# A change to a kernel

A Trainium2 kernel in Tile for eight cores. Each change is traced through the code before it is run; then its result is given, and at the end why.

## The reference

~~~python
import math
import jax, jax.numpy as jnp
from jax import lax
import numpy as np
D_MODEL = 1024
BATCH = 1
SEQ = 512
DEPTH = 2
HEAD_DIM = 64
A_GROUPS = ((128, 1), (512, 4), (2048, 16))
A_HEADS_PER_GROUP = 4
A_HEADS = A_HEADS_PER_GROUP * len(A_GROUPS)
A_WIDTH = A_HEADS * HEAD_DIM
B_HEADS = D_MODEL // HEAD_DIM
B_WIDTH = B_HEADS * HEAD_DIM
N_A = DEPTH // 2
N_B = DEPTH - N_A
D_FF = 2816
CONV_W = 3
ROPE_DIM = HEAD_DIM // 4
ROPE_THETA = 500000.0
BLK = 128
EPS = 1e-6
NEG = -1e30
kernel_name = "yoco_dilated_fox_convffn_trunk"
def rms_norm(x, g):
    x32 = x.astype(jnp.float32)
    y = x32 * lax.rsqrt(jnp.mean(x32 * x32, axis=-1, keepdims=True) + EPS)
    return (y * g.astype(jnp.float32)).astype(x.dtype)
def rope_tables(T):
    pos = jnp.arange(T, dtype=jnp.float32)
    inv = ROPE_THETA ** (-jnp.arange(0, ROPE_DIM, 2, dtype=jnp.float32) / ROPE_DIM)
    ang = pos[:, None] * inv[None, :]
    return jnp.cos(ang), jnp.sin(ang)
def apply_rope(t, cos, sin):
    half = ROPE_DIM // 2
    c = cos[None, :, None, :].astype(t.dtype)
    s = sin[None, :, None, :].astype(t.dtype)
    x1 = t[..., :half]
    x2 = t[..., half:ROPE_DIM]
    return jnp.concatenate([x1 * c - x2 * s, x2 * c + x1 * s, t[..., ROPE_DIM:]], axis=-1)
def banded_attention(q, k, v, n_back):
    N, L, H, D = q.shape
    nb = L // BLK
    qb = q.reshape(N, nb, BLK, H, D)
    kb = k.reshape(N, nb, BLK, H, D)
    vb = v.reshape(N, nb, BLK, H, D)
    def with_prev(t):
        prev = jnp.pad(t[:, :-1], ((0, 0), (1, 0), (0, 0), (0, 0), (0, 0)))
        return jnp.concatenate([prev, t], axis=2)
    kc, vc = with_prev(kb), with_prev(vb)
    s = jnp.einsum('nbqhd,nbkhd->nbhqk', qb, kc).astype(jnp.float32) * (D ** -0.5)
    rel = (jnp.arange(BLK)[:, None] + BLK) - jnp.arange(2 * BLK)[None, :]
    band = (rel >= 0) & (rel <= n_back)
    has_prev = (jnp.arange(nb)[:, None, None] > 0) | (jnp.arange(2 * BLK)[None, None, :] >= BLK)
    mask = band[None] & has_prev
    s = jnp.where(mask[None, :, None], s, NEG)
    m = jnp.max(s, axis=-1, keepdims=True)
    p = jnp.exp(s - m)
    l = jnp.sum(p, axis=-1, keepdims=True)
    o = jnp.einsum('nbhqk,nbkhd->nbqhd', (p / l).astype(v.dtype), vc)
    lse = (m + jnp.log(l))[..., 0]
    return o.reshape(N, L, H, D), lse.transpose(0, 1, 3, 2).reshape(N, L, H)
def dilated_mixer(xn, w_qkv, w_o, cos, sin):
    B, T, _ = xn.shape
    qkv = xn @ w_qkv
    q, k, v = jnp.split(qkv, 3, axis=-1)
    q = apply_rope(q.reshape(B, T, A_HEADS, HEAD_DIM), cos, sin)
    k = apply_rope(k.reshape(B, T, A_HEADS, HEAD_DIM), cos, sin)
    v = v.reshape(B, T, A_HEADS, HEAD_DIM)
    G = A_HEADS_PER_GROUP
    outs, lses = [], []
    for g, (window, r) in enumerate(A_GROUPS):
        L = T // r
        Lp = -(-L // BLK) * BLK
        def gather(t):
            t = t[:, :, g * G:(g + 1) * G].reshape(B, L, r, G, HEAD_DIM)
            t = t.transpose(0, 2, 1, 3, 4).reshape(B * r, L, G, HEAD_DIM)
            return jnp.pad(t, ((0, 0), (0, Lp - L), (0, 0), (0, 0)))
        o, lse = banded_attention(gather(q), gather(k), gather(v), window // r)
        o = o[:, :L].reshape(B, r, L, G, HEAD_DIM).transpose(0, 2, 1, 3, 4).reshape(B, T, G, HEAD_DIM)
        lse = lse[:, :L].reshape(B, r, L, G).transpose(0, 2, 1, 3).reshape(B, T, G)
        outs.append(o)
        lses.append(lse)
    alpha = jax.nn.softmax(jnp.stack(lses, axis=0), axis=0)
    o = jnp.concatenate([outs[g] * alpha[g][..., None].astype(outs[g].dtype)
                         for g in range(len(A_GROUPS))], axis=2)
    return o.reshape(B, T, A_WIDTH) @ w_o
def fox_mixer(xn, w_q, w_o, k, v, c):
    B, T, _ = xn.shape
    q = (xn @ w_q).reshape(B, T, B_HEADS, HEAD_DIM)
    c_t = c.transpose(0, 2, 1)
    scale = HEAD_DIM ** -0.5
    outs = []
    for i in range(T // BLK):
        q0, q1 = i * BLK, (i + 1) * BLK
        s = jnp.einsum('bqhd,bkhd->bhqk', q[:, q0:q1], k[:, :q1]).astype(jnp.float32) * scale
        s = s + (c_t[:, :, q0:q1, None] - c_t[:, :, None, :q1])
        causal = jnp.arange(q0, q1)[:, None] >= jnp.arange(q1)[None, :]
        s = jnp.where(causal, s, NEG)
        p = jax.nn.softmax(s, axis=-1).astype(v.dtype)
        outs.append(jnp.einsum('bhqk,bkhd->bqhd', p, v[:, :q1]))
    o = jnp.concatenate(outs, axis=1)
    return o.reshape(B, T, B_WIDTH) @ w_o
def conv_ffn(xn, w_up, cw, cb, w_down):
    a = xn @ w_up
    T = a.shape[1]
    ap = jnp.pad(a, ((0, 0), (CONV_W - 1, 0), (0, 0)))
    a = sum(ap[:, j:j + T] * cw[j] for j in range(CONV_W)) + cb
    gate, val = jnp.split(a, 2, axis=-1)
    return (jax.nn.gelu(gate, approximate=True) * val) @ w_down
def setup_float32(seed: int = 0) -> dict:
    key = jax.random.key(0)
    ks = jax.random.split(key, 14)
    def nrm(k, shape, fan_in):
        return jax.random.normal(k, shape, jnp.float32) * fan_in ** -0.5
    return {
        "x": jax.random.normal(ks[0], (BATCH, SEQ, D_MODEL), jnp.float32),
        "norm_gains": 1.0 + 0.05 * jax.random.normal(ks[1], (DEPTH, 4, D_MODEL), jnp.float32),
        "w_qkv_a": nrm(ks[2], (N_A, D_MODEL, 3 * A_WIDTH), D_MODEL),
        "w_o_a": nrm(ks[3], (N_A, A_WIDTH, D_MODEL), A_WIDTH),
        "w_q_b": nrm(ks[4], (N_B, D_MODEL, B_WIDTH), D_MODEL),
        "w_o_b": nrm(ks[5], (N_B, B_WIDTH, D_MODEL), B_WIDTH),
        "kv_norm": 1.0 + 0.05 * jax.random.normal(ks[6], (D_MODEL,), jnp.float32),
        "w_kvf": nrm(ks[7], (D_MODEL, 2 * B_WIDTH + B_HEADS), D_MODEL),
        "b_f": 3.0 + 0.5 * jax.random.normal(ks[8], (B_HEADS,), jnp.float32),
        "w_up": nrm(ks[9], (DEPTH, D_MODEL, 2 * D_FF), D_MODEL),
        "conv_w": nrm(ks[10], (DEPTH, CONV_W, 2 * D_FF), CONV_W),
        "conv_b": 0.01 * jax.random.normal(ks[11], (DEPTH, 2 * D_FF), jnp.float32),
        "w_down": nrm(ks[12], (DEPTH, D_FF, D_MODEL), D_FF),
    }
def reference_float32(x, norm_gains, w_qkv_a, w_o_a, w_q_b, w_o_b, kv_norm, w_kvf, b_f,
              w_up, conv_w, conv_b, w_down):
    B, T, _ = x.shape
    cos, sin = rope_tables(T)
    h = x
    k_sh = v_sh = c_sh = None
    for l in range(DEPTH):
        g = norm_gains[l]
        if l < N_A:
            mix = dilated_mixer(rms_norm(h, g[0]), w_qkv_a[l], w_o_a[l], cos, sin)
        else:
            if l == N_A:
                kvf = rms_norm(h, kv_norm) @ w_kvf
                k_sh = kvf[..., :B_WIDTH].reshape(B, T, B_HEADS, HEAD_DIM)
                v_sh = kvf[..., B_WIDTH:2 * B_WIDTH].reshape(B, T, B_HEADS, HEAD_DIM)
                log_f = jax.nn.log_sigmoid((kvf[..., 2 * B_WIDTH:] + b_f).astype(jnp.float32))
                c_sh = jnp.cumsum(log_f, axis=1)
            j = l - N_A
            mix = fox_mixer(rms_norm(h, g[0]), w_q_b[j], w_o_b[j], k_sh, v_sh, c_sh)
        h = h + rms_norm(mix, g[1])
        f = conv_ffn(rms_norm(h, g[2]), w_up[l], conv_w[l], conv_b[l], w_down[l])
        h = h + rms_norm(f, g[3])
    return h
_drawn_inputs = setup_float32
def setup_float32(seed=0):
    import zlib
    import numpy as np
    out = dict(_drawn_inputs(seed))
    spreads = {}
    factors = {'conv_b': 4.734}
    for name, (base, spread) in spreads.items():
        noise = np.random.default_rng([zlib.crc32(name.encode()), seed]).standard_normal(out[name].shape)
        drawn = base * np.exp(spread * noise) if base else spread * noise
        out[name] = __import__('jax').numpy.asarray(drawn.astype(out[name].dtype))
    for name, factor in factors.items():
        out[name] = (out[name] * factor).astype(out[name].dtype)
    return out
def setup_inputs():
    return {k: jnp.asarray(v).astype(jnp.bfloat16) for k, v in setup_float32(0).items()}
def reference(**inputs):
    out = reference_float32(**{k: v.astype(jnp.float32) for k, v in inputs.items()})
    return jax.tree.map(lambda v: v.astype(jnp.bfloat16), out)
~~~

## The kernel

This version passes the check below. Parts that the changes do not touch are left out, as marked.

~~~python
import numpy as np
import ml_dtypes
from concourse import bass, mybir
BF = mybir.dt.bfloat16
F32 = mybir.dt.float32
ACT = mybir.ActivationFunctionType
ALU = mybir.AluOpType
AX = mybir.AxisListType
P = 128
T = 512
D = 1024
KC = 8
TOK = 64
FF = 352
EPS = 1e-6
NEG = -1e30
GROUPS = [list(range(8))]
SUBS = ((0, 128), (128, 128), (256, 96))
def input_shard_spec():
    return {}
def _tables():
    u = np.arange(P)
# ... lines 23 to 26 left out
    for par in range(2):
        res = residues[par]
        for e in range(2):
            tq = 4 * u[:, None] + res[e]
            for b in range(4):
                tk = 4 * u[None, :] + res[b]
                ok = (tq - tk >= 0) & (tq - tk <= 128)
                masks[par, :, e, b * P:(b + 1) * P] = np.where(ok, 0.0, NEG)
            tk = 4 * u[None, :] + res[e]
            causal = tq >= tk
            masks[par, :, e, 512:640] = np.where(causal, 0.0, NEG)
            same = (tq % 16) == (tk % 16)
            masks[par, :, e, 640:768] = np.where(causal & same, 0.0, NEG)
        for b in range(4):
            ang = (4 * u + res[b]).astype(np.float32)[:, None] * inv[None, :]
            c, s = np.cos(ang), np.sin(ang)
            rope[par, :, b, 0] = np.concatenate([c, c], -1)
# ... lines 44 to 51 left out
    consts[:, 256:640] = 1.0
    consts[:, 640:768] = np.where(u[None, :] > u[:, None], NEG, 0.0)
    bf = ml_dtypes.bfloat16
    return masks.reshape(2, P, 1536).astype(bf), rope.reshape(2, P, 128), consts.astype(bf), sel.astype(bf)
def kernel(tc, ins, outs):
# ... lines 57 to 67 left out
    with ExitStack() as st:
        wp = st.enter_context(tc.sbuf_pool(name="wp", bufs=1))
        ps = st.enter_context(tc.psum_pool(name="ps", bufs=1))
        def psum(name, dtype=F32, banks=1):
            n = (512 if dtype == F32 else 1024) * banks
            return ps.tile([P, n], dtype, tag=f"ps{banks}", name=name, bufs=4 if banks == 1 else 2)
        def after(ins, fn):
            with tc.issue_after(ins.ins):
                return fn()
        EXPSET, GELUSET = "natural_log_exp_and_others", "gelu_apprx_tanh_and_others"
        nc.scalar.preload_act_table_set(EXPSET)
        ET = mybir.EngineType
        def warm(dst, n, rhs=None):
            rhs = utri if rhs is None else rhs
            w = rhs.shape[-1]
            for _ in range(n):
                nc.tensor.matmul(dst[:, 0:w], ident, rhs, start=True, stop=True, skip_group_check=True)
        def sb(shape, dtype, name):
            return wp.tile(shape, dtype, name=name)
# ... lines 87 to 89 left out
        nc.scalar.dma_start(out=cst[:], in_=consts_d[:, :])
        ident = cst[:, 0:128]
        utri = cst[:, 128:640]
        cmask = cst[:, 640:768]
# ... lines 94 to 97 left out
        xt_in = [wp.tile([P, D], BF, tag=f"xt{i}", name=f"x{i}") for i in range(4)]
        wqkv = sb([P, KC, 9, 64], BF, "wqkv")
        wq_src = ins["w_qkv_a"][0].rearrange("(c p) (q j f) -> p c q j f", p=P, q=9, j=4)
        def load_x(i):
            pp = par if i < 2 else 1 - par
            nc.sync.dma_start(out=xt_in[i][:], in_=xv[:, i % 2, bass.ds(pp, 1), :].rearrange("u o d -> u (o d)"))
        load_x(0)
        load_x(1)
        rope = sb([P, 4, 2, 16], F32, "rope")
        load_x(2)
        load_x(3)
        for k in range(KC):
            nc.sync.dma_start(out=wqkv[:, k], in_=wq_src[:, k, :, bass.ds(j, 1), :].rearrange("p q o f -> p q (o f)"))
        nc.sync.dma_start(out=rope[:].rearrange("p a b c -> p (a b c)"), in_=rope_d[bass.ds(par, 1)].rearrange("o p f -> p (o f)"))
        mask0 = sb([P, 2, 768], BF, "mask0")
        nc.sync.dma_start(out=mask0[:].rearrange("p a b -> p (a b)"), in_=masks_d[bass.ds(par, 1)].rearrange("o p f -> p (o f)"))
        xown = sb([TOK, D], BF, "xown")
        nc.sync.dma_start(out=xown[:], in_=x[bass.ds(pid * TOK, TOK), :])
        woAB = wp.tile([P, 8, D], BF, tag="big", bufs=2, name="woAB")
        woA, woB = woAB[:, 0:4], woAB[:, 4:8]
        woa = ins["w_o_a"][0].rearrange("(g j f) d -> g f j d", g=3, j=4)
        nc.sync.dma_start(out=woA[0:64], in_=woa[0])
        nc.sync.dma_start(out=woA[64:128], in_=woa[1])
        nc.sync.dma_start(out=woB[0:64], in_=woa[2])
        cw_in = sb([16, FF], BF, "cw_in")
        nc.sync.dma_start(out=cw_in[0:12], in_=ins["conv_w"].rearrange("l j (h f) -> (l j h) f", h=2)[:, bass.ds(pid * FF, FF)])
        nc.sync.dma_start(out=cw_in[12:16], in_=ins["conv_b"].rearrange("l (h f) -> (l h) f", h=2)[:, bass.ds(pid * FF, FF)])
        dep_on = [None]
        def late_dma(**kw):
            d = nc.sync.dma_start(**kw)
            if dep_on[0] is not None:
                tc.add_manual_dep(d.ins, dep_on[0].ins.name, mybir.DependencyInfo(mybir.DependencyClass.Sync, mybir.DependencyReason.DATA), reason="defer")
            return d
        wup, wdn = [], []
        def load_ffn(l):
            w = sb([P, KC, 2, FF], BF, f"wup{l}")
            src = ins["w_up"][l].rearrange("(c p) (g f) -> p c g f", p=P, g=2)
            for k in range(0, KC, 4):
                for g in range(2):
                    late_dma(out=w[:, k:k + 4, g], in_=src[:, k:k + 4, g, bass.ds(pid * FF, FF)])
            d = sb([P, 3, D], BF, f"wdn{l}")
            for s, (o, n) in enumerate(SUBS):
                late_dma(out=d[0:n, s], in_=ins["w_down"][l][bass.ds(pid * FF + o, n), :])
            wup.append(w)
            wdn.append(d)
        load_ffn(0)
        wk = sb([P, KC, P], BF, "wk")
# ... lines 145 to 148 left out
        wob = wp.tile([P, 8, D], BF, tag="big", bufs=2, name="wob")
        def load_layer1():
            late_dma(out=sel[:], in_=sel_d[bass.ds(pid, 1)].rearrange("o p f -> p (o f)"))
            kvf = ins["w_kvf"].rearrange("(c p) f -> p c f", p=P)
            late_dma(out=wv[:], in_=kvf[:, :, bass.ds(pid * P + D, P)])
            late_dma(out=wf[:], in_=kvf[:, :, 2 * D:2 * D + 16])
            late_dma(out=wk[:], in_=kvf[:, :, bass.ds(pid * P, P)])
            late_dma(out=wq[:], in_=ins["w_q_b"][0].rearrange("(c p) f -> p c f", p=P)[:, :, bass.ds(pid * P, P)])
            late_dma(out=bfb[:], in_=ins["b_f"].rearrange("(o f) -> o f", o=1).to_broadcast([P, 16]))
            dep_on[0] = None
        def load_layer1_rest():
            late_dma(out=wob[:], in_=ins["w_o_b"][0].rearrange("(c p) f -> p c f", p=P))
            load_ffn(1)
        onesD = sb([P, P], BF, "onesD")
        nc.vector.memset(onesD[:], 1.0 / D)
        pg = psum("pg", BF)
        nc.tensor.transpose(pg[:, 0:72], gains_in[:], ident[0:72, 0:72])
        gt = sb([P, 72], F32, "gt")
        nc.vector.tensor_copy(gt[:], pg[:, 0:72])
        def gain(l, n, k):
            i = (l * 4 + n) * 8 + k
            return gt[:, i:i + 1]
        def gain_row(l, n):
            i = (l * 4 + n) * 8
            return gt[:, i:i + 8]
        for k in range(KC):
            nc.vector.tensor_scalar(wqkv[:, k], wqkv[:, k], gain(0, 0, k), None, ALU.mult)
        rstd0 = sb([P, 4], F32, "rstd0")
        epst = sb([P, 1], F32, "epst")
        nc.vector.memset(epst[:], EPS)
        ssq0 = sb([P, 4], F32, "ssq0")
        sqj = sb([P, D], BF, "sqj")
        xT = wp.tile([P, KC, 4, P], BF, tag="xTt", name="xT")
        for i in range(4):
            nc.scalar.activation(sqj[:], xt_in[i][:], ACT.Square, accum_out=ssq0[:, i:i + 1])
            nc.scalar.activation(rstd0[:, i:i + 1], ssq0[:, i:i + 1], ACT.Ln, bias=epst[:], scale=1.0 / D)
            nc.scalar.activation(rstd0[:, i:i + 1], rstd0[:, i:i + 1], ACT.Exp, scale=-0.5)
            pt = psum("pt", BF)
            for k in range(KC):
                nc.tensor.transpose(pt[:, k * P:(k + 1) * P], xt_in[i][:, k * P:(k + 1) * P], ident)
            nc.vector.tensor_copy(xT[:, 0:4, i, :], pt[:, 0:512].rearrange("p (k t) -> p k t", k=4))
            nc.scalar.copy(xT[:, 4:8, i, :], pt[:, 512:1024].rearrange("p (k t) -> p k t", k=4))
        qk = sb([P, 2, 6, 64], BF, "qk")
        ko = sb([P, 2, 64], BF, "ko")
        v = [sb([P, 3, 64], BF, f"v{i}") for i in range(2)] + [sb([P, 1, 64], BF, f"v{i}") for i in (2, 3)]
        QKT = sb([P, 2, 4, P], BF, "QKT")
        KO = sb([64, 256], BF, "KO")
        def rope_apply(eng, r, i0, ni, n, name):
            t1 = sb([P, n, 16], F32, f"t1_{name}")
            t2 = sb([P, n, 16], F32, f"t2_{name}")
            if ni == 1:
                def tab(a, b, c):
                    return rope[:, i0, a, b:c].unsqueeze(1).to_broadcast([P, n, c - b])
            else:
                def tab(a, b, c):
                    return rope[:, i0:i0 + ni, a, b:c]
            eng.tensor_tensor(t1[:], r, tab(0, 0, 16), ALU.mult)
            eng.tensor_tensor(t2[:, :, 0:8], r[:, :, 8:16], tab(1, 0, 8), ALU.mult)
            eng.tensor_tensor(t2[:, :, 8:16], r[:, :, 0:8], tab(1, 8, 16), ALU.mult)
            eng.tensor_tensor(r, t1[:], t2[:], ALU.add)
        pqs = [psum("pq", banks=2) for _ in range(2)] + [psum("pqo") for _ in range(2)]
        with tc.manual_schedule(engines={ET.PE}):
            for k in range(KC):
                for i in (2, 3, 0, 1):
                    if i < 2:
                        nc.tensor.matmul(pqs[i][:, 0:384], xT[:, k, i, :], wqkv[:, k, 0:6, :], start=(k == 0), stop=(k == KC - 1))
                        nc.tensor.matmul(pqs[i][:, 512:704], xT[:, k, i, :], wqkv[:, k, 6:9, :], start=(k == 0), stop=(k == KC - 1))
                    else:
                        nc.tensor.matmul(pqs[i][:, 0:128], xT[:, k, i, :], wqkv[:, k, 3:7:3, :], start=(k == 0), stop=(k == KC - 1))
        def softmax_probs(S, heads, width, tagn, ncol):
            nm = wp.tile([P, 2], F32, tag="nm", bufs=4, name=f"nm{tagn}")
            S3 = S.rearrange("p (h w) -> p h w", h=heads)
            nc.vector.reduce_max(nm[:, 0:heads], S3[:, :, 0:width], axis=AX.X)
            nc.vector.tensor_scalar(nm[:, 0:heads], nm[:, 0:heads], -0.125, None, ALU.mult)
            pe = wp.tile([P, 1024], BF, tag="pe", bufs=3, name=f"pe{tagn}")
            pe3 = pe[:, 0:heads * ncol].rearrange("p (h w) -> p h w", h=heads)
            L = wp.tile([P, 2], F32, tag="L", bufs=4, name=f"L{tagn}")
            last = None
            dgs = []
            for hd in range(heads):
                last = nc.scalar.activation(pe3[:, hd, 0:width], S3[:, hd, 0:width], ACT.Exp, bias=nm[:, hd:hd + 1],
                                            scale=0.125, accum_out=L[:, hd:hd + 1])
                nc.vector.reciprocal(L[:, hd:hd + 1], L[:, hd:hd + 1])
                dg = wp.tile([P, P], BF, tag="dg", bufs=6, name=f"dg{tagn}{hd}")
                nc.vector.tensor_scalar(dg[:], ident, L[:, hd:hd + 1], None, ALU.mult)
                dgs.append(dg)
            return pe3, dgs
        def transpose_probs(dst, pe2, dg, blocks, tagn, eng):
            pT = psum(f"pT{tagn}")
            for n, b in enumerate(blocks):
                nc.tensor.matmul(pT[:, n * P:(n + 1) * P], pe2[:, b * P:(b + 1) * P], dg[:], start=True, stop=True)
            nb = len(blocks)
            src = pT[:, 0:nb * P].rearrange("p (b q) -> p b q", b=nb)
            if eng == 0:
                nc.vector.tensor_copy(dst, src)
            else:
                nc.scalar.copy(dst, src)
        PT0 = wp.tile([P, 2, 6, P], BF, tag="G", bufs=1, name="PT0")
        SA = [sb([P, 8, 32], BF, "SA0"), sb([64, 8, 32], BF, "SA1")]
        RA = [sb([P, 8, 32], BF, "RA0"), sb([64, 8, 32], BF, "RA1")]
        with tc.manual_schedule(engines={ET.PE, ET.DVE, ET.Activation}):
            for i in (2, 3):
                nc.vector.tensor_scalar(ko[:, i - 2, :], pqs[i][:, 0:64], rstd0[:, i:i + 1], None, ALU.mult)
            for i in range(2):
                nc.scalar.activation(qk[:, i].rearrange("p a b -> p (a b)"), pqs[i][:, 0:384], ACT.Copy, scale=rstd0[:, i:i + 1])
            rope_apply(nc.gpsimd, ko[:, :, 0:16], 2, 2, 2, "o")
            for i in (2, 3):
                nc.scalar.activation(v[i][:, 0, :], pqs[i][:, 64:128], ACT.Copy, scale=rstd0[:, i:i + 1])
            pto = psum("pto", BF)
            for i in range(2):
                rope_apply(nc.vector, qk[:, i, :, 0:16], i, 1, 6, f"{i}")
                pt = psum("ptq", BF)
                warm(pqs[2], 2)
                nc.tensor.transpose(pt[:, 0:128], qk[:, i, 0:2, :].rearrange("p a b -> p (a b)"), ident)
                nc.tensor.transpose(pt[:, 128:256], qk[:, i, 3:5, :].rearrange("p a b -> p (a b)"), ident)
                nc.tensor.transpose(pt[64:128, 256:384], qk[:, i, 2, :], ident)
                nc.tensor.transpose(pt[64:128, 384:512], qk[:, i, 5, :], ident)
                if i == 0:
                    for o in range(2):
                        nc.tensor.transpose(pto[0:64, o * P:(o + 1) * P], ko[:, o, :], ident)
                nc.vector.tensor_copy(QKT[:, i, 0:2].rearrange("p a b -> p (a b)"), pt[:, 0:256])
                nc.scalar.copy(QKT[64:128, i, 2:4].rearrange("p a b -> p (a b)"), pt[64:128, 256:512])
                if i == 0:
                    nc.scalar.copy(KO[:], pto[0:64, 0:256])
                nc.scalar.activation(v[i][:].rearrange("p a b -> p (a b)"), pqs[i][:, 512:704], ACT.Copy, scale=rstd0[:, i:i + 1])
            Ss = []
            nms = []
            for e in range(2):
                S = psum("S", banks=2)
                nc.tensor.matmul(S[:, 512:768], ident, mask0[:, e, 512:768], start=True, stop=False)
                nc.tensor.matmul(S[:, 512:640], QKT[64:128, e, 0], QKT[64:128, e, 1], start=False, stop=False)
                nc.tensor.matmul(S[:, 640:768], QKT[64:128, e, 2], QKT[64:128, e, 3], start=False, stop=True)
                nc.tensor.matmul(S[:, 0:512], ident, mask0[:, e, 0:512], start=True, stop=False)
                nc.tensor.matmul(S[:, 0:256], QKT[0:64, e, 0], QKT[0:64, :, 1, :], start=False, stop=False)
                nc.tensor.matmul(S[:, 256:512], QKT[0:64, e, 0], KO[:], start=False, stop=True)
                Ss.append(S)
            pes, Ls, dgs = [], [], []
            for e in range(2):
                nm = wp.tile([P, 4], F32, tag="nm", bufs=4, name=f"nma{e}")
                nc.vector.reduce_max(nm[:, 0:1], Ss[e][:, 512:768], axis=AX.X)
                nc.vector.reduce_max(nm[:, 1:2], Ss[e][:, 0:512], axis=AX.X)
                nc.vector.tensor_scalar(nm[:, 2:3], nm[:, 0:1], nm[:, 1:2], -0.125, ALU.max, ALU.mult)
                pe = wp.tile([P, 1024], BF, tag="pe", bufs=3, name=f"pea{e}")
                L = wp.tile([P, 2], F32, tag="L", bufs=4, name=f"La{e}")
                nc.scalar.activation(pe[:, 0:768], Ss[e][:, 0:768], ACT.Exp, bias=nm[:, 2:3], scale=0.125, accum_out=L[:, 0:1])
                pes.append(pe)
                Ls.append(L)
            O = psum("O", banks=2)
            warm(O, 7)
            for e in range(2):
                nc.vector.reciprocal(Ls[e][:, 0:1], Ls[e][:, 0:1])
                dg = wp.tile([P, P], BF, tag="dg", bufs=6, name=f"dga{e}")
                nc.vector.tensor_scalar(dg[:], ident, Ls[e][:, 0:1], None, ALU.mult)
                dgs.append(dg)
            pTs = []
            for e in range(2):
                for half in range(2):
                    pT = psum(f"pTa{e}{half}")
                    for n in range(3):
                        b = half * 3 + n
                        nc.tensor.matmul(pT[:, n * P:(n + 1) * P], pes[e][:, b * P:(b + 1) * P], dgs[e][:], start=True, stop=True)
                    (nc.scalar.copy if half == 0 else nc.vector.tensor_copy)(PT0[:, e, 3 * half:3 * half + 3], pT[:, 0:384].rearrange("p (b q) -> p b q", b=3))
                if e == 0:
                    warm(O, 2)
            for e in range(2):
                es = slice(e * P, (e + 1) * P)
                for b in range(4):
                    nc.tensor.matmul(O[0:64, es], v[b][:, 0, :], PT0[:, e, b, :], start=(b == 0), stop=(b == 3), skip_group_check=True)
                nc.tensor.matmul(O[64:128, es], v[e][:, 1, :], PT0[:, e, 4, :], start=True, stop=True, skip_group_check=True)
                nc.tensor.matmul(O[0:64, 512 + e * P:512 + (e + 1) * P], v[e][:, 2, :], PT0[:, e, 5, :], start=True, stop=True, skip_group_check=True)
                nc.vector.tensor_copy(SA[0][:, :, e * 16:(e + 1) * 16], O[:, es].rearrange("p (s u) -> p s u", s=8))
                nc.scalar.copy(SA[1][:, :, e * 16:(e + 1) * 16], O[0:64, 512 + e * P:512 + (e + 1) * P].rearrange("p (s u) -> p s u", s=8))
        def a2a(dst, src, pattern, **k):
            with tc.collective(replica_groups=GROUPS, shared_outs=[dst], sems=1) as cc:
                inc = cc.remote_dma_broadcast_einops(dst, src, remote_sem=cc.sems[0], **{k.get("kind", "rearrange"): pattern})
                cc.wait_inc(cc.sems[0], inc, acquire=[dst])
        with tc.collective(replica_groups=GROUPS, shared_outs=[RA[0][:], RA[1][:]], sems=2) as cc:
            incs = [cc.remote_dma_broadcast_einops(RA[a][:], SA[a][:], remote_sem=cc.sems[a], rearrange="R p S f -> S p R f") for a in range(2)]
            for a in range(2):
                cc.wait_inc(cc.sems[a], incs[a], acquire=[RA[a][:]])
        h = sb([P, KC, TOK], F32, "h")
        px = psum("px", BF)
        for k in range(KC):
            nc.tensor.transpose(px[:, k * TOK:(k + 1) * TOK], xown[:, k * P:(k + 1) * P], ident[0:TOK, 0:TOK])
        nc.vector.tensor_copy(h[:].rearrange("p k t -> p (k t)"), px[:, 0:512])
        pcw = psum("pcw", BF)
        cwt = sb([P, 3, 16], F32, "cwt")
        for s, (o, n) in enumerate(SUBS):
            nc.tensor.transpose(pcw[0:n, s * 16:(s + 1) * 16], cw_in[:, o:o + n], ident[0:16, 0:16])
            nc.vector.tensor_copy(cwt[0:n, s, :], pcw[0:n, s * 16:(s + 1) * 16])
        mix = psum("mix")
        with tc.manual_schedule(engines={ET.PE}):
            warm(mix, 7)
            for m in range(KC):
                for jj in range(4):
                    for a, w, kp in ((0, woA, P), (1, woB, 64)):
                        rhs = RA[a][:, 2 * jj:2 * jj + 2, :].rearrange("p r (e u) -> p u e r", e=2)
                        nc.tensor.matmul(mix[:, m * TOK:(m + 1) * TOK], w[0:kp, jj, m * P:(m + 1) * P], rhs,
                                         start=(jj == 0 and a == 0), stop=(jj == 3 and a == 1))
        last_exp = [None]
        def rstd_of(srcs, name):
            pm = psum(f"pm{name}")
            for q, src in enumerate(srcs):
                sq = wp.tile([P, 4, TOK], BF, tag="sq", bufs=4, name=f"sq{name}{q}")
                nc.scalar.activation(sq[:], src, ACT.Square)
                for k in range(4):
                    nc.tensor.matmul(pm[:, 0:TOK], onesD[:], sq[:, k, :], start=(q == 0 and k == 0), stop=(q == 1 and k == 3))
            r = wp.tile([P, TOK], F32, tag="rstd", bufs=2, name=f"rs{name}")
            nc.scalar.activation(r[:], pm[:, 0:TOK], ACT.Ln, bias=epst[:])
            last_exp[0] = nc.scalar.activation(r[:], r[:], ACT.Exp, scale=-0.5)
            return r
        def add_gather(src, l, n, name, g2=None):
            src3 = src.rearrange("p (k t) -> p k t", k=KC)
            halves = [slice(0, 4), slice(4, 8)]
            hb = wp.tile([P, KC, TOK], BF, tag="hb", bufs=2, name=f"hb{name}")
            mg = wp.tile([P, KC, TOK], F32, tag="mg", bufs=1, name=f"mg{name}")
            def g_b(row, ks):
                return row[:, ks].unsqueeze(2).to_broadcast([P, 4, TOK])
            if g2 is not None:
                g12 = wp.tile([P, KC], F32, tag="g12", bufs=2, name=f"g12{name}")
                hg = wp.tile([P, KC, TOK], F32, tag="hg", bufs=1, name=f"hg{name}")
                mgg = wp.tile([P, KC, TOK], F32, tag="mgg", bufs=1, name=f"mgg{name}")
                nc.vector.tensor_tensor(g12[:], gain_row(l, n), gain_row(*g2), ALU.mult)
                nc.gpsimd.tensor_tensor(hg[:], h[:], gain_row(*g2).unsqueeze(2).to_broadcast([P, KC, TOK]), ALU.mult)
                for ks in halves:
                    nc.vector.tensor_tensor(mgg[:, ks], src3[:, ks], g_b(g12, ks), ALU.mult)
            r = rstd_of([src3[:, ks] for ks in halves], name)
            for ks in halves:
                nc.vector.tensor_tensor(mg[:, ks], src3[:, ks], g_b(gain_row(l, n), ks), ALU.mult)
            rb = r[:].unsqueeze(1).to_broadcast([P, 4, TOK])
            for ks in halves:
                if g2 is not None:
                    nc.vector.tensor_tensor(mgg[:, ks], mgg[:, ks], rb, ALU.mult)
                    nc.vector.tensor_tensor(hb[:, ks], hg[:, ks], mgg[:, ks], ALU.add)
                else:
                    nc.vector.tensor_tensor(mg[:, ks], mg[:, ks], rb, ALU.mult)
                    last = nc.vector.tensor_tensor(hb[:, ks], h[:, ks], mg[:, ks], ALU.add)
            for ks in halves:
                if g2 is not None:
                    nc.vector.tensor_tensor(mg[:, ks], mg[:, ks], rb, ALU.mult)
                nc.vector.tensor_tensor(h[:, ks], h[:, ks], mg[:, ks], ALU.add)
            r2 = rstd_of([(h if g2 is not None else hb)[:, ks] for ks in halves], name + "n")
            XT = [wp.tile([P, 8, 4 * TOK], BF, tag=f"XT{q}", bufs=2, name=f"XT{name}{q}") for q in range(2)]
            R2 = wp.tile([P, 8, TOK], F32, tag="R2", bufs=2, name=f"R2{name}")
            with tc.collective(replica_groups=GROUPS, shared_outs=[XT[0][:], XT[1][:], R2[:]], sems=3) as cc:
                incs = []
                for q, (dst, sr) in enumerate(((XT[0], hb[:, 0:4].rearrange("p k t -> p (k t)")), (XT[1], hb[:, 4:8].rearrange("p k t -> p (k t)")), (R2, r2[:]))):
                    incs.append(cc.remote_dma_broadcast_einops(dst[:], sr, remote_sem=cc.sems[q], repeat="R p f -> S p R f"))
                for q, dst in enumerate((XT[0], XT[1], R2)):
                    cc.wait_inc(cc.sems[q], incs[q], acquire=[dst[:]])
            return XT, R2[:].rearrange("p r t -> p (r t)"), hb, r2
        def xt_k(XT, k):
            return XT[k // 4][:, :, (k % 4) * TOK:(k % 4 + 1) * TOK]
        first_up = [None]
        last_sr = [None]
        dgc = []
        for l in range(2):
            dg3 = sb([P, 3, P], BF, f"dgc{l}")
            n = SUBS[2][1]
            for jx in range(3):
                i = (l * 3 + jx) * 2 + 1
                nc.vector.tensor_scalar(dg3[0:n, jx, 0:n], ident[0:n, 0:n], cwt[0:n, 2, i:i + 1], None, ALU.mult)
            dgc.append(dg3)
        def ffn(l, XT, R2, token_major):
            G = wp.tile([P, 3, T], BF, tag="G", bufs=1, name=f"G{l}")
# ... lines 414 to 416 left out
            def up(key, ks):
                sx, half, (t0, t1) = key
                o, n = SUBS[sx]
                if key not in pus:
                    pus[key] = psum(f"pu{l}{sx}{half}{t0}")
                for k in ks:
                    rhs = xt_k(XT, k)[:, t0 // TOK:t1 // TOK]
                    mm = nc.tensor.matmul(pus[key][0:n, 0:t1 - t0], wup[l][:, k, half, o:o + n], rhs, start=(k == 0), stop=(k == KC - 1))
                return mm
            ap_t, gels, pcs = {}, {}, {}
            gi = [None]
            def conv(key):
                sx, half, (t0, t1) = key
# ... lines 430 to 434 left out
                if t0 == 0:
                    ap_t[sx, half] = wp.tile([P, T + 2], BF, tag="ap", bufs=3, name=f"ap{l}{sx}{half}")
                    nc.gpsimd.memset(ap_t[sx, half][:, 0:2], 0.0)
                ap = ap_t[sx, half]
                nc.vector.tensor_tensor(ap[0:n, 2 + t0:2 + t1], pus[key][0:n, 0:w], R2[0:n, t0:t1], ALU.mult)
                if (sx, half) == (2, 1):
                    pc = pcs[key] = psum(f"pc{l}{t0}")
# ... lines 442 to 444 left out
                else:
                    t, ta, tb = (wp.tile([P, T], BF, tag=f"cv{i}", bufs=2, name=f"cv{l}{sx}{half}{i}") for i in range(3))
                    nc.scalar.activation(t[0:n], ap[0:n, 2:T + 2], ACT.Copy, scale=cw[2])
                    nc.scalar.activation(ta[0:n], ap[0:n, 1:T + 1], ACT.Copy, scale=cw[1])
                    nc.vector.tensor_scalar(tb[0:n], ap[0:n, 0:T], cw[0], None, ALU.mult)
                    nc.vector.tensor_tensor(t[0:n], t[0:n], tb[0:n], ALU.add)
                    nc.vector.tensor_tensor(t[0:n], t[0:n], ta[0:n], ALU.add)
                    src = t
                if half == 0:
                    gels[sx] = wp.tile([P, T], BF, tag="gel", bufs=2, name=f"gel{l}{sx}")
                    gi[0] = nc.scalar.activation(gels[sx][0:n], src[0:n], ACT.Gelu_apprx_tanh, bias=cb)
                else:
                    nc.vector.scalar_tensor_tensor(G[0:n, sx, t0:t1], src[0:n, 0:w], cb, gels[sx][0:n, t0:t1], ALU.add, ALU.mult)
            SRs = [wp.tile([P, 8, 2, TOK], BF, tag="SR", bufs=4, name=f"SR{l}{ch}") for ch in range(4)]
            RRs = [wp.tile([P, 8, 2 * TOK], BF, tag="RR", bufs=4, name=f"RR{l}{ch}") for ch in range(4)]
            pds = {}
            def down(m, sxs):
                if m < 4:
                    if m // 2 not in pds:
                        pds[m // 2] = psum(f"pd{l}{m}", banks=2)
                    pd = pds[m // 2][:, (m % 2) * 512:(m % 2) * 512 + 512]
                else:
                    pd = psum(f"pd{l}{m}")[:, :]
                for sx in sxs:
                    n = SUBS[sx][1]
                    nc.tensor.matmul(pd, wdn[l][0:n, sx, m * P:(m + 1) * P], G[0:n, sx], start=(sx == 0), stop=(sx == 2))
                if sxs[-1] == 2:
                    src = pd.rearrange("p (s t) -> p s t", s=8)
                    if m % 2 == 0:
                        last_sr[0] = nc.vector.tensor_copy(SRs[m // 2][:, :, 0, :], src)
                    else:
                        nc.scalar.copy(SRs[m // 2][:, :, 1, :], src)
            with tc.manual_schedule(engines={mybir.EngineType.PE}):
                pus[order[0]] = psum(f"pu{l}first")
                warm(pus[order[0]], 9)
                up(order[0], range(0, 4))
                up(order[1], range(0, 4))
# ... lines 482 to 506 left out
            if not token_major:
                f = psum(f"f{l}")
                warm(f, 6)
            if token_major:
                f = [psum(f"f{l}{q}") for q in range(2)]
                with tc.manual_schedule(engines={mybir.EngineType.PE}):
                    for m in range(8):
                        for r in range(8):
                            nc.tensor.matmul(f[m // 4][0:TOK, (m % 4) * P:(m % 4 + 1) * P], RRs[m // 2][:, r, (m % 2) * TOK:(m % 2 + 1) * TOK], ident,
                                             start=(r == 0), stop=(r == 7), skip_group_check=True)
                return f
            with tc.manual_schedule(engines={mybir.EngineType.PE}):
                for ch in range(4):
                    for r in range(8):
                        nc.tensor.matmul(f[:, ch * 128:(ch + 1) * 128], ident, RRs[ch][:, r, :], start=(r == 0), stop=(r == 7), skip_group_check=True)
            return f
        XT, R2, _, _ = add_gather(mix[:, 0:512], 0, 1, "m0", (0, 2))
        f = ffn(0, XT, R2, False)
        dep_on[0] = first_up[0]
        load_layer1()
        def fold1():
            for w, g in ((wf, gt[:, 64:72]), (wv, gt[:, 64:72]), (wk, gt[:, 64:72]), (wq, gain_row(1, 0))):
                for k in range(KC):
                    nc.vector.tensor_scalar(w[:, k], w[:, k], g[:, k:k + 1], None, ALU.mult)
        with tc.issue_after(last_sr[0].ins):
            fold1()
        XT, R2, hb1, r1 = add_gather(f[:, 0:512], 0, 3, "e0")
        hn1 = sb([P, KC, TOK], BF, "hn1")
        nc.vector.tensor_tensor(hn1[:], hb1[:], r1[:].unsqueeze(1).to_broadcast([P, KC, TOK]), ALU.mult)
        pf = psum("pf")
        for k in range(KC):
# ... lines 538 to 540 left out
        nc.vector.tensor_tensor(fl[:], pf[0:TOK, 0:16], bfb[0:TOK], ALU.add)
        nc.vector.scalar_tensor_tensor(fa[:], fl[:], -1.0, fl[:], ALU.mult, ALU.max)
        nc.scalar.activation(fa[:], fa[:], ACT.Exp, scale=-1.0)
        nc.scalar.activation(fa[:], fa[:], ACT.Ln, bias=1.0)
        nc.vector.scalar_tensor_tensor(fl[:], fl[:], 0.0, fa[:], ALU.min, ALU.subtract)
# ... lines 546 to 553 left out
        CL = sb([16, 8, TOK], F32, "CL")
# ... lines 555 to 561 left out
        crow = sb([P, T], BF, "crow")
        nc.gpsimd.memset(crow[:], 0.0)
        clf = CL[:].rearrange("p r t -> p (r t)")
        nc.vector.tensor_copy(crow[0:16], clf)
        nc.vector.tensor_tensor(crow[32:48], clf, crow[0:16], ALU.subtract)
        V1 = sb([P, 4, P], BF, "V1")
        VT = sb([P, T], BF, "VT")
        pv = psum("pv")
        warm(pv, 8)
        for k in range(KC):
            first_pv = nc.tensor.matmul(pv[:, 0:T], wv[:, k, :], xt_k(XT, k), start=(k == 0), stop=(k == KC - 1))
# ... lines 573 to 589 left out
        SB = sb([P, 8, TOK], BF, "SB")
        RB = sb([P, 8, TOK], BF, "RB")
        o1 = psum("o1")
        def scores(i):
            W = (i + 1) * P
            S = psum(f"S1{i}", banks=2)
            for hd in range(2):
                hs = slice(hd * 64, (hd + 1) * 64)
                nc.tensor.matmul(S[:, hd * 512:hd * 512 + W], Q1[hs, i * P:(i + 1) * P], K1[hs, 0:W], start=True, stop=False)
            for hd in range(2):
                c0 = hd * 512
                nc.tensor.matmul(S[:, c0:c0 + W], sel[:, hd * P:(hd + 1) * P], crow[:, 0:W], start=False, stop=False)
                nc.tensor.matmul(S[:, c0 + i * P:c0 + W], ident, cmask, start=False, stop=True)
            return softmax_probs(S[:], 2, W, f"b{i}", 512)
        def values(i, pr):
            pe3, dgs = pr
            PT = wp.tile([P, 2, 4, P], BF, tag="PT", bufs=2, name=f"PT{i}")
            for hd in range(2):
                transpose_probs(PT[:, hd, 0:i + 1], pe3[:, hd], dgs[hd], range(i + 1), f"c{i}{hd}", hd)
            for hd in range(2):
                for b in range(i + 1):
                    nc.tensor.matmul(o1[hd * 64:(hd + 1) * 64, i * P:(i + 1) * P], V1[:, b, hd * 64:(hd + 1) * 64], PT[:, hd, b, :],
                                     start=(b == 0), stop=(b == i), skip_group_check=True)
            nc.vector.tensor_copy(SB[:, 2 * i:2 * i + 2, :], o1[:, i * P:(i + 1) * P].rearrange("p (s t) -> p s t", s=2))
# ... lines 614 to 622 left out
        mix = psum("mix1")
# ... lines 624 to 629 left out
        grow = wp.tile([TOK, D], BF, tag="xt2", name="grow")
        nc.scalar.dma_start(out=grow[:], in_=ins["norm_gains"][1, 3:4, :].to_broadcast([TOK, D]))
        hlo = sb([P, KC, TOK], BF, "hlo")
        hb2 = wp.tile([P, KC, TOK], BF, tag="hb", bufs=2, name="hb2")
        nc.gpsimd.tensor_copy(hb2[:], h[:])
        nc.gpsimd.tensor_tensor(hlo[:], h[:], hb2[:], ALU.subtract)
        tail = wp.tile([P, 2, D], F32, tag="xTt", name="tail")
# ... lines 637 to 652 left out
        orow = wp.tile([TOK, 2, 512], BF, tag="xt3", name="orow")
        oall = wp.tile([TOK, 2, 8, 512], BF, tag="big", bufs=2, name="oall")
# ... lines 655 to 664 left out
~~~

## The check

Each version is built for the chip and then run in the instruction-level simulator with its race detector on. The run must end, and the outputs must be finite and agree with the reference within bounds. A version can fail by a data race, a semaphore race, a deadlock, NaN or inf, wrong values, a read of memory that it has not written, or a refusal by the build. The simulator fills memory that was never written with NaN and refuses most reads of bytes that still belong to an earlier tile. Tile gives a tile its slot at its first write; tiles of one tag take their slots in the order in which the code first writes them, while other ready work may be reordered; a deadlock over slots is found when the kernel is built.

## Change 1, to the kernel above

~~~diff
--- before.py
+++ after.py
@@ -116,6 +116,7 @@
         woAB = wp.tile([P, 8, D], BF, tag="big", bufs=2, name="woAB")
         woA, woB = woAB[:, 0:4], woAB[:, 4:8]
         woa = ins["w_o_a"][0].rearrange("(g j f) d -> g f j d", g=3, j=4)
+        nc.gpsimd.memset(woB[64:128], 0.0)
         nc.sync.dma_start(out=woA[0:64], in_=woa[0])
         nc.sync.dma_start(out=woA[64:128], in_=woa[1])
         nc.sync.dma_start(out=woB[0:64], in_=woa[2])
@@ -244,44 +245,47 @@
             else:
                 nc.scalar.copy(dst, src)
         PT0 = wp.tile([P, 2, 6, P], BF, tag="G", bufs=1, name="PT0")
-        SA = [sb([P, 8, 32], BF, "SA0"), sb([64, 8, 32], BF, "SA1")]
-        RA = [sb([P, 8, 32], BF, "RA0"), sb([64, 8, 32], BF, "RA1")]
+        SA = [sb([P, 8, 32], BF, "SA0"), sb([P, 8, 32], BF, "SA1")]
+        nc.gpsimd.memset(SA[1][64:128], 0.0)
+        RA = [sb([P, 8, 32], BF, "RA0"), sb([P, 8, 32], BF, "RA1")]
         with tc.manual_schedule(engines={ET.PE, ET.DVE, ET.Activation}):
+            scr = psum("scr")
+            warm(scr, 5)
             for i in (2, 3):
                 nc.vector.tensor_scalar(ko[:, i - 2, :], pqs[i][:, 0:64], rstd0[:, i:i + 1], None, ALU.mult)
+            for i in (2, 3):
+                nc.vector.tensor_scalar(v[i][:, 0, :], pqs[i][:, 64:128], rstd0[:, i:i + 1], None, ALU.mult)
             for i in range(2):
                 nc.scalar.activation(qk[:, i].rearrange("p a b -> p (a b)"), pqs[i][:, 0:384], ACT.Copy, scale=rstd0[:, i:i + 1])
+            for i in range(2):
+                nc.scalar.activation(v[i][:].rearrange("p a b -> p (a b)"), pqs[i][:, 512:704], ACT.Copy, scale=rstd0[:, i:i + 1])
             rope_apply(nc.gpsimd, ko[:, :, 0:16], 2, 2, 2, "o")
-            for i in (2, 3):
-                nc.scalar.activation(v[i][:, 0, :], pqs[i][:, 64:128], ACT.Copy, scale=rstd0[:, i:i + 1])
-            pto = psum("pto", BF)
             for i in range(2):
                 rope_apply(nc.vector, qk[:, i, :, 0:16], i, 1, 6, f"{i}")
+            Ss = [psum("S", banks=2) for e in range(2)]
+            pts = []
+            for i in range(2):
                 pt = psum("ptq", BF)
-                warm(pqs[2], 2)
                 nc.tensor.transpose(pt[:, 0:128], qk[:, i, 0:2, :].rearrange("p a b -> p (a b)"), ident)
                 nc.tensor.transpose(pt[:, 128:256], qk[:, i, 3:5, :].rearrange("p a b -> p (a b)"), ident)
                 nc.tensor.transpose(pt[64:128, 256:384], qk[:, i, 2, :], ident)
                 nc.tensor.transpose(pt[64:128, 384:512], qk[:, i, 5, :], ident)
+                nc.tensor.matmul(Ss[i][:, 512:768], ident, mask0[:, i, 512:768], start=True, stop=False)
+                nc.tensor.matmul(Ss[i][:, 0:512], ident, mask0[:, i, 0:512], start=True, stop=False)
                 if i == 0:
+                    pto = psum("pto", BF)
                     for o in range(2):
                         nc.tensor.transpose(pto[0:64, o * P:(o + 1) * P], ko[:, o, :], ident)
-                nc.vector.tensor_copy(QKT[:, i, 0:2].rearrange("p a b -> p (a b)"), pt[:, 0:256])
+                (nc.scalar.copy if i == 0 else nc.vector.tensor_copy)(QKT[:, i, 0:2].rearrange("p a b -> p (a b)"), pt[:, 0:256])
                 nc.scalar.copy(QKT[64:128, i, 2:4].rearrange("p a b -> p (a b)"), pt[64:128, 256:512])
                 if i == 0:
                     nc.scalar.copy(KO[:], pto[0:64, 0:256])
-                nc.scalar.activation(v[i][:].rearrange("p a b -> p (a b)"), pqs[i][:, 512:704], ACT.Copy, scale=rstd0[:, i:i + 1])
-            Ss = []
-            nms = []
             for e in range(2):
-                S = psum("S", banks=2)
-                nc.tensor.matmul(S[:, 512:768], ident, mask0[:, e, 512:768], start=True, stop=False)
+                S = Ss[e]
                 nc.tensor.matmul(S[:, 512:640], QKT[64:128, e, 0], QKT[64:128, e, 1], start=False, stop=False)
                 nc.tensor.matmul(S[:, 640:768], QKT[64:128, e, 2], QKT[64:128, e, 3], start=False, stop=True)
-                nc.tensor.matmul(S[:, 0:512], ident, mask0[:, e, 0:512], start=True, stop=False)
                 nc.tensor.matmul(S[:, 0:256], QKT[0:64, e, 0], QKT[0:64, :, 1, :], start=False, stop=False)
                 nc.tensor.matmul(S[:, 256:512], QKT[0:64, e, 0], KO[:], start=False, stop=True)
-                Ss.append(S)
             pes, Ls, dgs = [], [], []
             for e in range(2):
                 nm = wp.tile([P, 4], F32, tag="nm", bufs=4, name=f"nma{e}")
@@ -293,8 +297,13 @@
                 nc.scalar.activation(pe[:, 0:768], Ss[e][:, 0:768], ACT.Exp, bias=nm[:, 2:3], scale=0.125, accum_out=L[:, 0:1])
                 pes.append(pe)
                 Ls.append(L)
+            h = sb([P, KC, TOK], F32, "h")
+            px = psum("px", BF)
+            for k in range(KC):
+                nc.tensor.transpose(px[:, k * TOK:(k + 1) * TOK], xown[:, k * P:(k + 1) * P], ident[0:TOK, 0:TOK])
+            nc.vector.tensor_copy(h[:].rearrange("p k t -> p (k t)"), px[:, 0:512])
             O = psum("O", banks=2)
-            warm(O, 7)
+            warm(O, 4)
             for e in range(2):
                 nc.vector.reciprocal(Ls[e][:, 0:1], Ls[e][:, 0:1])
                 dg = wp.tile([P, P], BF, tag="dg", bufs=6, name=f"dga{e}")
@@ -308,8 +317,6 @@
                         b = half * 3 + n
                         nc.tensor.matmul(pT[:, n * P:(n + 1) * P], pes[e][:, b * P:(b + 1) * P], dgs[e][:], start=True, stop=True)
                     (nc.scalar.copy if half == 0 else nc.vector.tensor_copy)(PT0[:, e, 3 * half:3 * half + 3], pT[:, 0:384].rearrange("p (b q) -> p b q", b=3))
-                if e == 0:
-                    warm(O, 2)
             for e in range(2):
                 es = slice(e * P, (e + 1) * P)
                 for b in range(4):
@@ -317,7 +324,7 @@
                 nc.tensor.matmul(O[64:128, es], v[e][:, 1, :], PT0[:, e, 4, :], start=True, stop=True, skip_group_check=True)
                 nc.tensor.matmul(O[0:64, 512 + e * P:512 + (e + 1) * P], v[e][:, 2, :], PT0[:, e, 5, :], start=True, stop=True, skip_group_check=True)
                 nc.vector.tensor_copy(SA[0][:, :, e * 16:(e + 1) * 16], O[:, es].rearrange("p (s u) -> p s u", s=8))
-                nc.scalar.copy(SA[1][:, :, e * 16:(e + 1) * 16], O[0:64, 512 + e * P:512 + (e + 1) * P].rearrange("p (s u) -> p s u", s=8))
+                nc.scalar.copy(SA[1][0:64, :, e * 16:(e + 1) * 16], O[0:64, 512 + e * P:512 + (e + 1) * P].rearrange("p (s u) -> p s u", s=8))
         def a2a(dst, src, pattern, **k):
             with tc.collective(replica_groups=GROUPS, shared_outs=[dst], sems=1) as cc:
                 inc = cc.remote_dma_broadcast_einops(dst, src, remote_sem=cc.sems[0], **{k.get("kind", "rearrange"): pattern})
@@ -326,11 +333,6 @@
             incs = [cc.remote_dma_broadcast_einops(RA[a][:], SA[a][:], remote_sem=cc.sems[a], rearrange="R p S f -> S p R f") for a in range(2)]
             for a in range(2):
                 cc.wait_inc(cc.sems[a], incs[a], acquire=[RA[a][:]])
-        h = sb([P, KC, TOK], F32, "h")
-        px = psum("px", BF)
-        for k in range(KC):
-            nc.tensor.transpose(px[:, k * TOK:(k + 1) * TOK], xown[:, k * P:(k + 1) * P], ident[0:TOK, 0:TOK])
-        nc.vector.tensor_copy(h[:].rearrange("p k t -> p (k t)"), px[:, 0:512])
         pcw = psum("pcw", BF)
         cwt = sb([P, 3, 16], F32, "cwt")
         for s, (o, n) in enumerate(SUBS):
@@ -338,12 +340,12 @@
             nc.vector.tensor_copy(cwt[0:n, s, :], pcw[0:n, s * 16:(s + 1) * 16])
         mix = psum("mix")
         with tc.manual_schedule(engines={ET.PE}):
-            warm(mix, 7)
+            warm(mix, 4)
             for m in range(KC):
                 for jj in range(4):
-                    for a, w, kp in ((0, woA, P), (1, woB, 64)):
+                    for a, w in ((0, woA), (1, woB)):
                         rhs = RA[a][:, 2 * jj:2 * jj + 2, :].rearrange("p r (e u) -> p u e r", e=2)
-                        nc.tensor.matmul(mix[:, m * TOK:(m + 1) * TOK], w[0:kp, jj, m * P:(m + 1) * P], rhs,
+                        nc.tensor.matmul(mix[:, m * TOK:(m + 1) * TOK], w[:, jj, m * P:(m + 1) * P], rhs,
                                          start=(jj == 0 and a == 0), stop=(jj == 3 and a == 1))
         last_exp = [None]
         def rstd_of(srcs, name):
~~~

### Trace

1. Hunks in order.
 - Hunk 1: a GpSimd memset of `woB[64:128]` (tag `big`), ahead of the three weight DMAs.
 - Hunk 2: `SA[1]` and `RA[1]` become `[P, 8, 32]`, with a memset of `SA[1][64:128]`. A new PSUM tile `scr` (tag `ps1`) takes 5 warm matmuls. The `v[2]`, `v[3]` scaling moves to VectorE, and the `v[0]`, `v[1]` scaling moves earlier on ScalarE. Both ropes run before the transposes. `warm(pqs[2], 2)` goes. The mask matmuls into `Ss[i]` move up among the transposes, `pto` is created inside the loop, and one `QKT` copy goes to ScalarE.
 - Hunk 3: `h` and `px` (`ps1`) move into the manual block, and `warm(O, 7)` becomes 4.
 - Hunk 4: `warm(O, 2)` goes.
 - Hunk 5: the copy to `SA[1]` is limited to `[0:64]`.
 - Hunk 6: the old `h`/`px` block goes.
 - Hunk 7: `warm(mix, 4)`, and all `mix` matmuls use K=128.

2. `nc.gpsimd.memset(woB[64:128], 0.0)`. `woB` is `woAB[:, 4:8]`, so the bytes are partitions 64–127, chunks 4–7. The DMAs write `woA[0:64]`, `woA[64:128]` (chunks 0–3) and `woB[0:64]`. None overlaps the memset. Could the new first write disturb the order of tag `big`? That order is `woAB`, `wob`, `oall`, with the memset as the first write of `woAB`; it needs no earlier tile, as `woAB` is the first of the tag. GpSimd writing SBUF is legal.

3. `SA[1]` rows 64–127. The memset writes 64:128 and the ScalarE copies write `SA[1][0:64, :, e * 16:(e + 1) * 16]` for e=0 (columns 0–15) and e=1 (16–31). Every byte of `[128, 8, 32]` therefore has a writer before `remote_dma_broadcast_einops(RA[a][:], SA[a][:], ...)` reads it. Is the memset ordered before that read? Both name the same tile, so the dependency is tracked. SBUF growth: a `[64, ...]` tile already reserves its bytes on all 128 partitions, so the sum stays the same.

4. `RA[1]` and the einops. For a=1 the pattern `"R p S f -> S p R f"` now sees the same shape as a=0, which already works with 128 partitions. Source and destination agree. The wait uses the returned `incs[1]`, so a different increment follows along by itself, and `cc.sems[1]` is still its own semaphore.

5. `mix` matmuls. For a=1, lhsT is `woB[:, jj, m*P:(m+1)*P]`, K=128, and rhs is `RA[1][:, 2*jj:2*jj+2, :]`, K=128, 64 columns. Rows 64–127 contribute 0·0. Both zeros are written bytes on every core, since each core runs the same memsets, so no NaN enters. The accumulation flags are unchanged: start at jj=0,a=0 and stop at jj=3,a=1.

6. `ps2` slots (two of 2 banks). First-write order: `pq0`, `pq1`, `S0`, `S1`, `O`. `S0` is first written by `nc.tensor.matmul(Ss[i][:, 512:768], ident, ...)` at i=0, right after the ptq0 transposes. It needs `pq0` to be free. Readers of `pq0` are the ScalarE `qk` activation i=0 and the `v[0]` activation. Does either wait on PE work behind the mask matmul? The ScalarE order is qk0, qk1, v0, v1, then the `QKT` copies, and the first four need only the projections and `rstd0`. `S1` follows likewise after qk1 and v1. Had v0 stayed behind the copies in the loop, ScalarE would have had to pass the `KO` copy first, while `pto` sits behind the mask on PE; the move of v0 and v1 avoids that cycle.

7. `ps1` slots (four of 1 bank). First-write order: `pqo0`, `pqo1`, `scr`, `ptq0`, `pto`, `ptq1`, `px`, then `pTa00`, `pTa01`, `pTa10`, `pTa11`. With `pqo0`, `pqo1`, `scr`, `ptq0` live, the fifth, `pto`, needs one freed. `scr` has only its five PE writes, all earlier on PE. `pqo` readers are now the VectorE `ko` and `v[2]`, `v[3]` ops, the first four VectorE ops in the block. `ptq1` and `px` take others of these slots, whose readers depend on nothing later. `pTa00` and its followers need the copies of `ptq0`, `pto` or `px`, all of which precede in their queues. The `px` reader on VectorE sits before the reciprocals, and the PE px transposes come before `warm(O, 4)`, which agrees.

8. Cross-queue cycle through the manual orders.
 - PE: scr, ptq0, S0 masks, pto, ptq1, S1 masks, scores 0, scores 1, px, warm O, pT.
 - VectorE: ko, v2, v3, rope0, rope1, QKT copy i=1, four maxima with their scalings, h copy, reciprocals.
 - ScalarE: qk0, qk1, v0, v1, QKT copies for i=0, KO, the QKT high copy for i=1, exp0, exp1.
 
 ptq0 needs rope0, which needs qk0. pto needs the GpSimd rope on `ko`, which needs the first VectorE ops. ptq1 needs rope1. Scores need all copies. exp0 needs the max from VectorE; the h copy needs px, which needs only xown and a slot; the reciprocal needs exp0. `O` needs the `S0` slot, freed by exp0 and the maxima, neither of which waits for O. Every edge points backwards in these lists, so no cycle.

9. Accumulation in `Ss`. `[:, 512:768]` starts in bank 1 of the tile and `[:, 0:512]` in bank 0. Does a second start clear the first group's bits? The Trainium skill's PSUM page states that `first_mm` clears the 2 KiB bank holding the output across the quadrants written; the two are different banks, and the transposes between go to `ps1` tiles in other banks. Later matmuls into 512:640, 640:768, 0:256 and 256:512 use `start=False` and so add to the mask. Four open groups at once: the projection loop already keeps six open in separate banks, so the group check has met this form.

10. VectorE `v[i]` scaling: one PSUM fp32 tensor, a `[P,1]` scalar from `rstd0`, bf16 out to SBUF, the same form as the `ko` line. Legal. `v[0]` and `v[1]` (192 columns from 512:704) fill `[P,3,64]`. `rope_apply` for both i precedes the transposes, and `qk[:, i]` is fully written by the activation.

11. Partially written `ptq`: the high half is written only at 64:128 and read only at `pt[64:128, 256:512]`. For i=1 VectorE and ScalarE read one bank; Tile orders accesses of two engines to one bank, so no collision. At i=0 both copies run on ScalarE.

12. `h` and `px` move. `px[:, 0:512]` receives 8 × 64 columns and the copy reads the same 512. Its only inputs are `xown` and `ident`, neither of which comes from the collective. `h` remains in function scope for `add_gather`. `scr` is 512 fp32 and `utri` is 512 wide, which fits one bank. The removed warms wrote no value that is read.

13. Weighing. The left-out lines of conv, down, ffn and `_tables` do not touch the altered names as far as the printed lines show. The riskiest new access is the early write of `Ss[0]` into the slot of `pq0`; it closes by the hoisted `nc.scalar.activation(v[i][:].rearrange(...), pqs[i][:, 512:704], ...)` loop. The next is the K=128 read of rows 64–127, closed by the two memsets. No fault was found, so the forecast is a pass.

Verdict before the run: it passes the check (chance of passing: 90 in 100).

### Result

The version passed the check.

## Why change 1 passed

A near version gave wrong values:

~~~text
AssertionError: relative error 9.455494e-01 > 2e-2
assert 0.945549367893564 < 0.02
~~~

From that version to this one (the hunks that bear on the fault; 6 others are left out):

~~~diff
--- before.py
+++ after.py
@@ -339,11 +341,11 @@
         mix = psum("mix")
         with tc.manual_schedule(engines={ET.PE}):
-            warm(mix, 6)
-            for a, w, kp in ((0, woA, P), (1, woB, 64)):
-                for m in range(KC):
-                    for jj in range(4):
+            warm(mix, 4)
+            for m in range(KC):
+                for jj in range(4):
+                    for a, w in ((0, woA), (1, woB)):
                         rhs = RA[a][:, 2 * jj:2 * jj + 2, :].rearrange("p r (e u) -> p u e r", e=2)
-                        nc.tensor.matmul(mix[:, m * TOK:(m + 1) * TOK], w[0:kp, jj, m * P:(m + 1) * P], rhs,
-                                         start=(jj == 0 and a == 0), stop=(jj == 3 and a == 1), skip_group_check=True)
+                        nc.tensor.matmul(mix[:, m * TOK:(m + 1) * TOK], w[:, jj, m * P:(m + 1) * P], rhs,
+                                         start=(jj == 0 and a == 0), stop=(jj == 3 and a == 1))
         last_exp = [None]
         def rstd_of(srcs, name):
~~~

The place most easily broken is `mix`, one bank holding eight 64-column groups (8 × 64 = 512 fp32). Every group begins with `start=(jj == 0 and a == 0)`. A Trainium skill page (PSUM) states the deciding rule: a `first_mm` matmul clears the written-bits of the whole 2 KiB bank on the quadrants it writes, leaving the data, and a matmul without it overwrites where the bit is clear.

The passing order `for m`, `for jj`, `for a` finishes all eight matmuls of one `m` before the next `m` starts, so a cleared bit harms nothing.

The near version put `a` outermost. Its a=0 pass issues eight starts, and each start clears the bits of the groups before it. In the a=1 pass, m = 0 to 6 at jj=0 overwrite the four `woA` terms already summed; only m=7 keeps them. `skip_group_check=True` presumably silenced the group check there. The message, relative error 9.455494e-01, names no line, but finite wrong values fit this loss, and in the hunk printed here the loop order is the only difference that changes a sum.

The K=128 reads add zero, because `nc.gpsimd.memset(woB[64:128], 0.0)` and `nc.gpsimd.memset(SA[1][64:128], 0.0)` fill the new rows.

On a chip. No chip run of this version is shown, and a pass in the simulator leaves that open.

The trace in hindsight. The forecast was right. Steps 6 to 8 decided slots and queues, steps 3 and 5 the zero rows.

Step 5 notes only that "The accumulation flags are unchanged"; it never tests the eight starts in the one bank of `mix` against the loop order. Step 9 applies that very rule, but to `Ss`.

Step 7 is false in "need the copies of `ptq0`, `pto` or `px`": the four tiles before the four `pTa` tiles are `ptq0`, `pto`, `ptq1` and `px`, so the readers of `ptq1` count too. They also precede, so the finding stands.

Step 9 guessed at the group check; the pass settles that, and the doubt over a slot cycle.

To carry over. When matmul loops over groups sharing a PSUM bank and quadrant are reordered, check that no group's `start` falls between another group's first and last matmul, above all where `skip_group_check=True` is added.
